# A change to a kernel

A Trainium2 kernel in raw Bass. Each change is traced through the code before it is run; then its result is given, and at the end why.

## The inputs

From the reference program:

~~~python
D_MODEL = 1024
BATCH = 1
SEQ = 256
DEPTH = 2
MEM_LEN = 256
MIX_WIDTH = D_MODEL
HG_WIDTH = MIX_WIDTH // 2
HG_HEADS = 4
HG_DK = HG_WIDTH // HG_HEADS
HG_DV = HG_WIDTH // HG_HEADS
HG_CHUNK = 64
ATT_WIDTH = MIX_WIDTH - HG_WIDTH
ATT_HEADS = 8
ATT_DH = ATT_WIDTH // ATT_HEADS
DILATED_PATTERNS = ((128, 1), (512, 4), (2048, 16))
ROPE_THETA = 10000.0
X_HEADS = 4
X_DH = D_MODEL // X_HEADS
N_GROUPS = 4
EXPERTS_PER_GROUP = 4
N_EXPERTS = N_GROUPS * EXPERTS_PER_GROUP
TOP_K_IN_GROUP = 2
EXPERT_FF = 512
NORM_EPS = 1e-6
IN_PROJ_WIDTH = 4 * HG_WIDTH + 3 * ATT_WIDTH
IN_SPLITS = (HG_WIDTH, 2 * HG_WIDTH, 3 * HG_WIDTH, 4 * HG_WIDTH,
             4 * HG_WIDTH + ATT_WIDTH, 4 * HG_WIDTH + 2 * ATT_WIDTH)
kernel_name = 'hybrid_hgrn2_dilated_attn_hmoe'
F32 = jnp.float32
_drawn_inputs = setup_inputs
def setup_inputs(seed: int = 0) -> dict:
    key = jax.random.key(seed)
    ks = jax.random.split(key, 24)
    def w(k, shape, fan_in):
        return jax.random.normal(k, shape, F32) * (fan_in ** -0.5)
    def gain(k, shape):
        return 1.0 + 0.02 * jax.random.normal(k, shape, F32)
    return {
        'x': jax.random.normal(ks[0], (BATCH, SEQ, D_MODEL), F32),
        'mem': jax.random.normal(ks[1], (BATCH, MEM_LEN, D_MODEL), F32),
        'positions': (jnp.arange(SEQ, dtype=jnp.int32)[None, :]
                      + jax.random.randint(ks[2], (BATCH, 1), 0, 4096, dtype=jnp.int32)),
        'norm_mix': gain(ks[3], (DEPTH, D_MODEL)),
        'w_in': w(ks[4], (DEPTH, D_MODEL, IN_PROJ_WIDTH), D_MODEL),
        'hg_lower_bounds': 1.0 + 0.1 * jax.random.normal(ks[5], (DEPTH, HG_WIDTH), F32),
        'hg_out_norm': gain(ks[6], (DEPTH, HG_WIDTH)),
        'w_out': w(ks[7], (DEPTH, MIX_WIDTH, D_MODEL), MIX_WIDTH),
        'norm_cross': gain(ks[8], (DEPTH, D_MODEL)),
        'norm_mem': gain(ks[9], (DEPTH, D_MODEL)),
        'wq_x': w(ks[10], (DEPTH, D_MODEL, D_MODEL), D_MODEL),
        'wkv_x': w(ks[11], (DEPTH, D_MODEL, 2 * D_MODEL), D_MODEL),
        'wo_x': w(ks[12], (DEPTH, D_MODEL, D_MODEL), D_MODEL),
        'norm_ffn': gain(ks[13], (DEPTH, D_MODEL)),
        'w_router_group': w(ks[14], (DEPTH, D_MODEL, N_GROUPS), D_MODEL),
        'w_router_expert': w(ks[15], (DEPTH, D_MODEL, N_EXPERTS), D_MODEL),
        'w_gate': w(ks[16], (DEPTH, N_EXPERTS, D_MODEL, EXPERT_FF), D_MODEL),
        'w_up': w(ks[17], (DEPTH, N_EXPERTS, D_MODEL, EXPERT_FF), D_MODEL),
        'w_down': w(ks[18], (DEPTH, N_EXPERTS, EXPERT_FF, D_MODEL), EXPERT_FF),
        'norm_final': gain(ks[19], (D_MODEL,)),
    }
def setup_inputs(seed=0):
    import zlib
    import numpy as np
    out = dict(_drawn_inputs(seed))
    spreads = {}
    factors = {'norm_cross': 4.041, 'norm_mem': 3.051, 'norm_final': 2.844}
    for name, (base, spread) in spreads.items():
        noise = np.random.default_rng([zlib.crc32(name.encode()), seed]).standard_normal(out[name].shape)
        drawn = base * np.exp(spread * noise) if base else spread * noise
        out[name] = __import__('jax').numpy.asarray(drawn.astype(out[name].dtype))
    for name, factor in factors.items():
        out[name] = (out[name] * factor).astype(out[name].dtype)
    return out
~~~

## The kernel

This version passes the check below. Parts that the changes do not touch are left out, as marked.

~~~python
import math
from contextlib import ExitStack
import numpy as np
import concourse.bass as bass
from concourse import mybir
P = 128
ALU = mybir.AluOpType
ACT = mybir.ActivationFunctionType
F32 = mybir.dt.float32
I32 = mybir.dt.int32
BF16 = mybir.dt.bfloat16
AX = mybir.AxisListType.X
D = 1024
C = D // P
T = 256
M = T // P
DEPTH = 2
HG_HEADS = 4
# ... lines 19 to 22 left out
N_GROUPS = 4
N_EXPERTS = 16
FF = 512
W = 512
# ... lines 27 to 32 left out
UNITS = ["k0", "k1", "v0", "v1", "hf", "hq", "hi", "av", "hg", "aq", "ak", "o0", "o1", "q0", "q1", "p0", "p1"]
SUMS, Q_SUMS, P_SUMS = "sums", "qsums", "psums"
ALL_SUMS = (SUMS, Q_SUMS, P_SUMS)
SAME_SLOT = {P_SUMS: Q_SUMS}
SUMS_AFTER = {"av": SUMS, "q1": Q_SUMS, "p1": P_SUMS}
KV_UNITS = 4
TOP, HALF, QUARTER = 7, P // 2, P // 4
PAIRS = N_EXPERTS // 2
FIRST_SEVENTHS = [("m1", "A"), ("m2", "D")]
BETWEEN = [[("m6", "D"), ("m5", "D")], [("m7", "D"), ("m3", "D")], [("hg0", "D")], [("hg1", "D")],
           [("aq0", "D")], [("aq1", "D")], [("ak0", "D")], [("ak1", "D")]]
def job_list():
    quarters = [(m, c) for m in range(M) for c in range(2)]
    jobs = [(f"t1_{m}{c}", "D") for m, c in quarters]
    jobs += [(f"{name}{k}", "A") for name in ("hf", "hq") for k in range(2)]
    jobs += FIRST_SEVENTHS
    for j, some in enumerate(BETWEEN):
        jobs += some + [(f"lev{j}_{m}", "D") for m in range(M)]
    jobs += [("m4", "D")] + [(f"{name}{m}", "A") for name in ("qT", "kT") for m in range(M)]
    jobs += [("cross", "D")]
    jobs += [(f"hp{m}", "D") for m in range(M)]
    jobs += [(f"s{k}", "D") for k in range(6)] + [(f"t2_{m}", "A") for m in range(M)]
    jobs += [(f"et{k}", "DA"[k % 2]) for k in range(6)]
# ... lines 56 to 63 stand in the diff
    return jobs + [("rank", "D")]
JOBS = job_list()
NAMES = [n for n, _ in JOBS]
NJ = len(JOBS)
EMPTIER = dict(JOBS)
NTH = {n: sum(w == EMPTIER[n] for _, w in JOBS[:i + 1]) for i, (n, _) in enumerate(JOBS)}
EMPTIED = {w: sum(x == w for _, x in JOBS) for w in "AD"}
FIRST_ROWS = (0, 1)
OPENED_AT = {"wo00": "et0", "wo10": "et0", "wo01": "et2", "wo11": "et2", "p_2": "t5_00"}
ONTO = {"q_6": "q_1", "q_7": "q_6", "q_4": "q_7", "q_3": "q_5", "p_6": "p_1", "p_4": "p_7", "p_3": "p_5"}
def bank_plan(more):
    bank_of, before, free, begun = {}, {}, [(i % 8, None) for i in range(1, 9)], set()
    def begin(name):
        begun.add(name)
        bank_of[name], before[name] = free.pop(0)
    for name in NAMES + more:
        for early, at in OPENED_AT.items():
            if at == name:
                begin(early)
        if name in more:
            free.sort(key=lambda bank: bank[0] in FIRST_ROWS)
        if name in ONTO:
            bank_of[name], before[name] = bank_of[ONTO[name]], ONTO[name]
        elif name not in begun:
# ... lines 88 to 92 left out
LAST_USE = {"hf": "hf1", "hq": "hq1", "hi": "m4", "av": "m3", SUMS: "m5", "aq": "aq1", "ak": "ak1", "hg": "hg1",
            "o0": "wo01", "o1": "wo11", "q0": "q_3", "q1": "q_4", Q_SUMS: "q_5", "p0": "p_2", "p1": "p_3", P_SUMS: "p_4"}
EXPERT_UNITS = [(p, s) for p in range(PAIRS) for s in range(6)]
def unit_places():
# ... lines 97 to 107 left out
    for layer, key, slot in order:
        if slot in ALL_SUMS:
            slot = places[layer, slot][0]
        elif slot is None:
# ... lines 112 to 124 left out
DENSE_JOBS = 20
# ... lines 126 to 154 left out
def trunk(nc, x_in, mem_in, pos_in, inv_in, gains_in, og_in, w_mix, w_router, w_experts, nf_in, out):
    ctx = ExitStack()
    with ctx:
# ... lines 158 to 164 left out
        hT = sb("hT", [P, C, T])
        keys = sb("keys", [P, 2, C, T])
# ... lines 167 to 172 left out
        work = sb("work", [P, 4, HG_HEADS * T])
        S = late[:, 2 * M * W:3 * M * W].rearrange("p (m a t) -> p m a t", m=M, a=HG_HEADS)
        PT = sb("PT", [P, 3, ATT_HEADS, P])
        S01 = PT[:, 2, 0:HG_HEADS, :]
# ... lines 177 to 179 left out
        lev = sb("lev", [P, 8, P])
# ... lines 181 to 192 left out
        before = sb("before", [P, P], BF16)
        ones = sb("ones", [P, P], BF16)
        chosen = sb("chosen", [P, M, N_EXPERTS], BF16)
        Q = work[:, 0, :].rearrange("p (a t) -> p a t", a=HG_HEADS)
        K = work[:, 1, :].rearrange("p (a t) -> p a t", a=HG_HEADS)
        F = work[:, 2, :].rearrange("p (a t) -> p a t", a=HG_HEADS)
        TOT = work[:, 3, :].rearrange("p (a t) -> p a t", a=HG_HEADS)
# ... lines 200 to 220 left out
        banks = [ctx.enter_context(nc.psum_tensor(f"bank{i}", [P, W], F32)) for i in range(8)]
        loaded = [[sem(f"loaded{s}_{half}") for half in range(2)] for s in range(SLOTS + 3)]
        last_loaded = [[sem(f"last_loaded{s}_{c}") for c in range(4)] for s in range(2, 6)]
        kv_loaded, kv_done, kv_emptied = sem("kv_loaded"), sem("kv_done"), sem("kv_emptied")
# ... lines 225 to 238 left out
        job_done = sem("job_done")
        empt = {"A": sem("emptied_by_scalar"), "D": sem("emptied_by_vector")}
# ... lines 241 to 302 left out
        def unit(name, L=0):
            return slot_view(PLACES[L, name][0]).rearrange("p (c n) -> p c n", c=C)
# ... lines 305 to 307 left out
        def wait_free(eng, L, key, half=1):
            slot, _, had = PLACES[L, key]
            if had is None or slot >= SLOTS and had[0] != L:
                if slot >= SLOTS:
                    wait_job(eng, L, {LATE: "ap1", KEYS: "sx11", WORK: "pt11"}[slot])
# ... lines 313 to 317 left out
            elif old in UNITS[:KV_UNITS]:
# ... lines 319 to 321 left out
        def later(view, j):
            h = 1 << (j - 1)
            return view.rearrange("p (b u i) -> p b u i", u=2, i=h)[:, :, 1, :]
# ... lines 325 to 327 left out
        final_gain = lev[:, :, :].rearrange("p a t -> p (a t)")
        router = og[:, 0:C * (N_GROUPS + N_EXPERTS)].rearrange("p (c n) -> p c n", c=C)
        kv_unit = late[:, 0:C * W].rearrange("p (c n) -> p c n", c=C)
# ... lines 331 to 337 left out
        def rows_block(m, k):
            return hT[:, 4 * k:4 * k + 4, m * P:(m + 1) * P]
        def weight_block(L, name, k):
            return unit(name, L)[:, 4 * k:4 * k + 4, :]
# ... lines 342 to 366 left out
        sloti = wsm[:, 220:224].bitcast(I32)
        base16 = wsm[:, 224:240]
        mostf = wsm[:, 240:241]
        most = wsm[:, 241:242].bitcast(I32)
# ... lines 371 to 375 left out
        rowsT = [hT[:, :, 0:P], hT[:, :, P:T]]
# ... lines 377 to 391 left out
        def either_way(eng, L, routed, dense, routed_first=None, routed_last=None, dense_first=None, dense_last=None):
# ... lines 393 to 410 left out
        def _(sp):
            for m in range(M):
                sp.dma_start(E[:, m * D:(m + 1) * D], mem_in[m * P:(m + 1) * P, :]).then_inc(mem_loaded[m], 16)
            def load_half(slot, src, half):
                n = C * W // 2
# ... lines 416 to 419 left out
            for L in range(DEPTH):
# ... lines 421 to 430 left out
                for i, key in enumerate(EXPERT_UNITS):
# ... lines 432 to 437 left out
                    elif had == (L, (0, 1)):
                        continue
                    elif last(L) and key[0] >= PAIRS // 2:
# ... lines 441 to 449 left out
                        else:
                            for c in range(4):
                                for each in two:
                                    part = slice(c * D, (c + 1) * D)
# ... lines 454 to 458 left out
        def _(pe):
# ... lines 460 to 477 left out
            def project(L, name, lhs, m, w):
                b = open_bank(L, name)
                for c in range(C):
                    last = nc.tensor.matmul(b[:, :], lhs[:, c, m * P:(m + 1) * P], w[:, c, :], start=(c == 0), stop=(c == C - 1))
                close(last)
            def project_T(L, name, rhs, w, n2, halves=()):
                b = open_bank(L, name)
                for k in range(2):
                    for c in range(C):
                        if halves and k == 0 and c % 4 == 0:
                            wait_emptied(pe, L, halves[c // 4])
                        last = nc.tensor.matmul(b[:, k * T:(k + 1) * T], w[:, c, (n2 + k) * P:(n2 + k + 1) * P],
                                                rhs[:, c, :], start=(c == 0), stop=(c == C - 1))
                close(last)
            def halves_of(k, steps):
                lo, hi = 2 * steps[0] - k * C, 2 * steps[-1] + 2 - k * C
                return range(max(lo, 0), max(min(hi, C), 0))
            def kv_job(j, b, w, memory, chunks=range(C), parts=None):
                for k in range(2 if j < 4 else 1):
                    for c in halves_of(k, chunks) if j < 4 else chunks:
                        if parts and k == 0 and c % 4 == 0:
                            parts(c // 4)
                            if c == 4 and j == 0:
                                pe.wait_ge(mem_gained, 4)
                        if j < 4:
                            n = (2 * (j % 2) + k) * P
                            last = nc.tensor.matmul(b[:, k * T:(k + 1) * T], w[:, c, n:n + P], memory[:, c, :], start=(c == 0), stop=(c == C - 1))
                        else:
                            last = nc.tensor.matmul(b[:, :], memory[:, c, (j % 2) * P:(j % 2 + 1) * P], w[:, c, :], start=(c == 0), stop=(c == C - 1))
                if chunks[-1] == C - 1:
                    last.then_inc(kv_done, 1)
            def next_kv(j, b, chunks=range(C)):
                pe.wait_ge(kv_loaded, 16 * (j // 2 + 1))
                kv_job(j, b, kv_unit, memT, chunks)
            pe.wait_ge(ident_done, 2)
            for _ in range(14):
                nc.tensor.matmul(banks[0][:, 0:P], ident[:, :], ident[:, :], start=True, stop=True)
            memrow = E[:, 0:M * D].rearrange("p (m d) -> p m d", m=M)
            for m in range(M):
                pe.wait_ge(mem_scaled, m + 1)
                for c2 in range(2):
                    b = banks[4 + 2 * m + c2]
                    for k, s in enumerate(by_columns(memrow, m, c2)):
                        last = nc.tensor.transpose(b[:, k * P:(k + 1) * P], s, ident[:, :])
                    last.then_inc(mem_tr, 1)
# ... lines 523 to 535 stand in the diff
                if sums_read:
                    sums_read()
                for m in range(M):
# ... lines 539 to 545 stand in the diff
                        project_T(L, f"{name}{k}", hT, unit(name, L), 2 * k, ("t1_10", "t1_11") if (name, k) == ("hf", 0) else ())
                def rows_by(name):
                    wait_unit(L, name[:2])
                    project(L, name, hT, int(name[2]), unit(name[:2], L))
                def seventh(name):
                    rows_at, sums_at, weights, weights_at = {
                        "m1": (rows_block(0, 0), 0, weight_block(L, "hi", 0), 0), "m2": (rows_block(0, 1), 0, weight_block(L, "hi", 1), 0),
                        "m5": (token_sums(0), 1, weight_block(L, SUMS, 0), 1), "m6": (token_sums(1), 2, weight_block(L, SUMS, 1), 2),
                        "m7": (token_sums(2), 3, weight_block(L, "av", 0), 3), "m3": (token_sums(3), 4, weight_block(L, "av", 1), 0),
                        "m4": (rows_block(1, 1), 0, weight_block(L, "hi", 0), 7)}[name]
                    if name in ("m1", "m2"):
                        wait_loaded(pe, L, "hi", int(name[1]) - 1)
                    if name == "m3":
                        wait_unit(L, "av")
                    if sums_at:
                        pe.wait_ge(token_sum, 4 * L + sums_at)
                    if weights_at:
                        pe.wait_ge(weight_sum, 7 * L + weights_at)
                    b = open_bank(L, name)
                    for c in range(4):
                        last = nc.tensor.matmul(b[:, :], rows_at[:, c, :], weights[:, c, :], start=(c == 0), stop=(c == 3))
# ... lines 567 to 569 left out
                for j, some in enumerate(BETWEEN):
# ... lines 571 to 573 left out
                        else:
                            rows_by(name)
                    if j == 0:
                        pe.wait_ge(f_done, 2 * L + 2)
                        wait_emptied(pe, L, "hq1")
                    if j == TOP:
                        pe.wait_ge(q_done, 16 * L + 2 * j)
                        pe.wait_ge(k_done, 14 * L + 2 * (j - 1))
                        tops = [open_bank(L, f"lev{j}_{m}") for m in range(M)]
                        for a in range(HG_HEADS):
                            for m, b in enumerate(tops):
                                last = nc.tensor.matmul(b[HALF * m:HALF * (m + 1), a * HALF:(a + 1) * HALF], K[:, a, m * P:m * P + HALF],
                                                        Q[:, a, m * P + HALF:(m + 1) * P], start=True, stop=True)
                                if a + 1 == HG_HEADS:
                                    close(last)
                        continue
                    for m in range(M):
                        if j >= 1:
                            pe.wait_ge(q_done, 16 * L + 2 * (j - 1) + m + 1)
                        if j >= 2:
                            pe.wait_ge(k_done, 14 * L + 2 * (j - 2) + m + 1)
# ... lines 595 to 606 stand in the diff
                    for m in range(M):
                        pe.wait_ge(rot_done, 4 * L + 2 * w + m + 1)
                        rr = rot[:, (2 * w + m) * W:(2 * w + m + 1) * W]
                        transposes(L, f"{name}{m}", [rr[:, k * P:(k + 1) * P] for k in range(4)])
                pe.wait_ge(q_done, 16 * L + 16)
                pe.wait_ge(k_done, 14 * L + 14)
                b = open_bank(L, "cross")
                for a in range(HG_HEADS):
                    last = nc.tensor.matmul(b[:, a * P:(a + 1) * P], K[:, a, 0:P], Q[:, a, P:T], start=True, stop=True)
                close(last)
                wait_emptied(pe, L, "lev7_1")
                wait_emptied(pe, L, "m4")
                for m in range(M):
                    if m:
                        wait_emptied(pe, L, "cross")
                    b = open_bank(L, f"hp{m}")
                    for a in range(HG_HEADS):
                        o = b[:, a * P:(a + 1) * P]
                        last = nc.tensor.matmul(o, S[:, m, a, :], hi[:, m, a * P:(a + 1) * P], start=True, stop=(m == 0))
                        if m:
                            last = nc.tensor.matmul(o, S01[:, a, :], hi[:, 0, a * P:(a + 1) * P], start=False, stop=True)
# ... lines 628 to 642 left out
                def shares_T(k):
# ... lines 644 to 646 left out
                    else:
                        jb, h0 = k % 2, 4 * (k // 4)
                        src = [E[:, D + (h0 + i) * T + jb * P:D + (h0 + i) * T + (jb + 1) * P] for i in range(4)]
# ... lines 650 to 663 left out
                def rows_out(name, n, m, chunks):
                    w = unit(f"{name[0]}{n}", L)
                    for c in chunks:
                        last = nc.tensor.matmul(held[name[1:], n, m][:, :], hT[:, c, m * P:(m + 1) * P], w[:, c, :], start=(c == 0), stop=(c == C - 1))
# ... lines 668 to 692 left out
                for i, (n, m) in enumerate(outputs):
                    if i == 0:
# ... lines 695 to 697 left out
                        close(rows_out("owo", n, m, range(6, C)))
                    else:
                        close(rows_out("owo", n, m, range(4, C)))
                def q_seventh(name):
                    rows_at, sums_at, weights, weights_at = {
# ... lines 703 to 705 left out
                        "q_4": (rows_block(1, 1), 0, weight_block(L, "q1", 0), 4)}[name]
# ... lines 707 to 730 left out
                        h = 2 * g + i
                        for k in range(2):
                            last = nc.tensor.matmul(b[:, i * T:(i + 1) * T], QxT[:, 2 * h + k, m * P:(m + 1) * P],
                                                    KT[:, 2 * h + k, :], start=(k == 0), stop=(k == 1))
                    close(last)
                def memory_weights(g):
                    pe.wait_ge(px_scaled, 4 * L + 2 * g + 2)
                    for jb in range(2):
                        transposes(L, f"pt{g}{jb}", [Px[:, m, 2 * g + i, jb * P:(jb + 1) * P] for i in range(2) for m in range(M)])
                def memory_values(g):
                    wait_emptied(pe, L, f"pt{g}1")
                    for h in (2 * g, 2 * g + 1):
                        b = open_bank(L, f"px{h}")
                        for half in range(2):
                            n = h * T + half * P
                            for jb in range(2):
                                last = nc.tensor.matmul(b[:, half * T:(half + 1) * T], Vx[:, jb, n:n + P],
                                                        PTx[:, jb, h, :, :].rearrange("p m t -> p (m t)"), start=(jb == 0), stop=(jb == 1))
                        close(last)
                memory_scores(0, 1, "q_7")
# ... lines 751 to 758 stand in the diff
                    rows_at, sums_at, weights, weights_at = {
                        "p_1": (rows_block(1, 0), 0, weight_block(L, "p0", 0), 0), "p_2": (rows_block(1, 1), 0, weight_block(L, "p0", 1), 0),
                        "p_5": (token_sums(0), 2, weight_block(L, P_SUMS, 0), 1), "p_6": (token_sums(1), 3, weight_block(L, P_SUMS, 1), 2),
                        "p_7": (token_sums(2), 1, weight_block(L, "p1", 0), 3), "p_3": (token_sums(3), 4, weight_block(L, "p1", 1), 0),
                        "p_4": (rows_block(0, 1), 0, weight_block(L, "p0", 0), 4)}[name]
                    if name == "p_1":
                        wait_loaded(pe, L, "p0", 0)
                        wait_emptied(pe, L, "px0")
                        wait_emptied(pe, L, "px1")
                    if sums_at:
                        pe.wait_ge(p_token_sum, 4 * L + sums_at)
                    if weights_at:
                        pe.wait_ge(p_weight_sum, 4 * L + weights_at)
                    b = open_bank(L, name) if chunks[0] == 0 else bank(name)
                    for c in chunks:
                        last = nc.tensor.matmul(b[:, :], rows_at[:, c, :], weights[:, c, :], start=(name not in ONTO and c == 0),
                                                stop=(c == 3), skip_group_check=(name in ONTO))
                    if chunks[-1] == 3:
                        close(last)
                NR = N_GROUPS + N_EXPERTS
# ... lines 779 to 782 left out
                def logits(m):
# ... lines 784 to 786 left out
                    for c in range(C):
                        if c % 4 == 0:
                            wait_emptied(pe, L, f"t5_{m}{c // 4}")
                        for i in range(2):
                            part = slice(HALF * i, HALF * (i + 1))
                            last = nc.tensor.matmul(b[part, 0:NR], hT[:, c, m * P + HALF * i:m * P + HALF * (i + 1)], router[:, c, :],
                                                    start=(c == 0), stop=(c == C - 1))
# ... lines 794 to 814 left out
                def router_kv(i, chunks=range(C)):
                    if L + 1 < DEPTH:
                        name = f"router_kv{i}"
                        if chunks[0] == 0:
# ... lines 819 to 821 left out
                        next_kv(i, banks[BANK[name]], chunks)
# ... lines 823 to 826 left out
                def keep_busy():
                    if L + 1 == DEPTH:
                        wait_emptied(pe, L, BANK_BEFORE["router_kv0"])
                        nc.tensor.matmul(banks[BANK["router_kv0"]][:, :], ident[:, :], hT[:, 0:2, :], start=True, stop=True)
# ... lines 831 to 842 left out
                router_kv(0, range(6, C))
                router_kv(1)
                def fill(p, s, quarters=range(4)):
                    for q in quarters:
                        if L + 1 == DEPTH and p + 1 == PAIRS and s >= 2:
                            pe.wait_ge(last_loaded[s - 2][q], 16)
                        elif q % 2 == 0:
# ... lines 850 to 854 left out
                def gate_up(p):
                    for g in range(2):
                        for c in range(C):
                            if g == 0 and c % 4 == 0:
                                pe.wait_ge(r_rowsT[L], 2 * p + 1 + c // 4)
                            for b2 in range(2):
# ... lines 861 to 863 left out
                                last = nc.tensor.matmul(banks[2 + g][b2 * CAP:(b2 + 1) * CAP, :], rows_T_of(p)[:, c, b2 * CAP:(b2 + 1) * CAP],
                                                        w, start=(c == 0), stop=(c == C - 1))
                            if p == 0 and g == 0 and c == C // 2 - 1:
# ... lines 867 to 938 left out
                def dense(p):
                    n4 = 4 * p + 4
                    for b2 in range(2):
                        for s in (b2, 2 + b2):
                            fill(p, s)
                            w = expert_unit(p, s).rearrange("p (c n) -> p c n", c=C)
                            for m in range(M):
                                if s < 2:
                                    pe.wait_ge(d_act[L], n4 + 2 * b2)
                                for c in range(C):
                                    last = nc.tensor.matmul(banks[(0 if s < 2 else 2) + m][:, :], hT[:, c, m * P:(m + 1) * P],
                                                            w[:, c, :], start=(c == 0), stop=(c == C - 1))
# ... lines 951 to 984 left out
        def _(act):
# ... lines 986 to 999 left out
            with nc.allow_non_contiguous_dma(reason="small vectors, once"):
                act.dma_start(early[:, 0:M].bitcast(I32), pos_in.rearrange("(m p) -> p m", p=P)).then_inc(angles_loaded, 16)
# ... lines 1002 to 1005 left out
            act.dma_start(by_slot.rearrange("(g p) d -> p g d", p=P), S[:, :, :, :].rearrange("p m a t -> p (m a t)").unsqueeze(1).to_broadcast([P, PAIRS, D]))\
# ... lines 1007 to 1024 left out
            for L in range(DEPTH):
# ... lines 1026 to 1028 left out
                def empty(name, dst, func=ACT.Copy, scale=1.0, view=None):
                    wait_job(act, L, name)
                    src = bank(name)[:, :] if view is None else view
                    nc.scalar.activation(dst, src, func, scale=scale).then_inc(empt["A"], 1)
# ... lines 1033 to 1041 left out
                def load_kv(u):
                    act.dma_start(late[:, 0:C * W], w_mix[L + 1, u, :, :]).then_inc(kv_loaded, 16)
# ... lines 1044 to 1057 left out
                for k in range(2):
                    empty(f"hq{k}", Q[:, 2 * k:2 * k + 2, :], view=halves(f"hq{k}"))
# ... lines 1060 to 1072 left out
                for m in range(M):
                    empty(f"t2_{m}", hT[:, 0:4, m * P:(m + 1) * P], view=bank(f"t2_{m}")[:, :].rearrange("p (c t) -> p c t", c=4))
                act.dma_start(og[:, 0:C * (N_GROUPS + N_EXPERTS)], w_router[L, :, :]).then_inc(router_loaded, 16)
# ... lines 1076 to 1086 left out
                empty("ap1", hT[:, 6:8, :], view=halves("ap1"))
# ... lines 1088 to 1096 left out
                for k, (g, m) in enumerate(SX_ORDER):
                    if k == 2:
                        empty("q_4", q_block(L, 1, 1), view=q_found("q_4"))
# ... lines 1100 to 1104 left out
                    last.then_inc(empt["A"], 1)
                for h in (1, 3):
                    empty(f"px{h}", hT[:, 2 * h:2 * h + 2, :], view=halves(f"px{h}"))
# ... lines 1108 to 1172 left out
        def _(pool):
# ... lines 1174 to 1177 left out
            nc.gpsimd.iota(PT[:, 0, 0, :].bitcast(I32), pattern=[[1, P]], base=P, channel_multiplier=-1)
            nc.gpsimd.iota(PT[:, 1, 0, :].bitcast(I32), pattern=[[1, P]], base=0, channel_multiplier=0)
            nc.gpsimd.iota(PT[:, 1, 1, :].bitcast(I32), pattern=[[0, P]], base=0, channel_multiplier=1).then_inc(iota_done, 1)
# ... lines 1181 to 1189 left out
            nc.gpsimd.memset(S[:, :, :, :], 0.0).then_inc(zeroed, 1)
# ... lines 1191 to 1200 left out
            for l in range(1, DEPTH):
                nc.gpsimd.tensor_tensor(memT[:, :, :], memT[:, :, :], gains[:, l, 16:24].unsqueeze(2).to_broadcast([P, C, T]), ALU.mult)\
                  .then_inc(memg_done, 1)
            for L in range(DEPTH):
# ... lines 1205 to 1211 left out
                if L:
                    pool.wait_ge(kv_done, 8 * L + 8)
                    nc.gpsimd.memset(S[:, :, :, :], 0.0).then_inc(late_reset, 1)
# ... lines 1215 to 1236 left out
                for j in range(7):
                    h = 1 << j
                    tj = [F] + tots
                    for m in range(M):
                        kv = K[:, :, m * P:(m + 1) * P].rearrange("p a (b u i) -> p a b u i", u=2, i=h)[:, :, :, 0, :]
                        tv = tj[j][:, :, m * (P // h):(m + 1) * (P // h)].rearrange("p a (b u) -> p a b u", u=2)[:, :, :, 1]
                        wait_job(pool, L, f"lev{j + 1}_{m}")
                        nc.gpsimd.tensor_tensor(kv, kv, tv.unsqueeze(3).to_broadcast([P, HG_HEADS, P // (2 * h), h]), ALU.mult)\
# ... lines 1245 to 1249 left out
                for m in range(M):
                    pool.wait_ge(hms_done, 2 * L + m + 1)
                    root(hrs[:, m, :], hss[:, m, :], P, HG_HEADS).then_inc(hrs_done, 1)
# ... lines 1253 to 1268 left out
        def _(dve):
# ... lines 1270 to 1281 left out
            for m in range(M):
                for c2 in range(2):
                    dve.wait_ge(mem_tr, 2 * m + c2 + 1)
                    V.tensor_tensor(hT[:, 4 * c2:4 * c2 + 4, m * P:(m + 1) * P],
                                    banks[4 + 2 * m + c2][:, :].rearrange("p (c t) -> p c t", c=4),
                                    gains[:, 0, 16 + 4 * c2:20 + 4 * c2].unsqueeze(2).to_broadcast([P, 4, P]), ALU.mult)\
# ... lines 1288 to 1295 left out
            link(V.tensor_copy(posf, early[:, 0:M].bitcast(I32)))
# ... lines 1297 to 1320 left out
            dif, fi, pi = (PT[:, 0, 0, :].bitcast(I32), PT[:, 1, 0, :].bitcast(I32), PT[:, 1, 1, :].bitcast(I32))
            tmp = PT[:, 2, 0, :].bitcast(I32)
# ... lines 1323 to 1345 left out
            V.tensor_scalar(lev[:, 0, :], dif, float(P), None, ALU.is_equal)
            for j in range(7):
                link(V.tensor_scalar(tmp, fi, j, None, ALU.logical_shift_right))
                link(V.tensor_scalar(lev[:, j + 1, :], tmp, 1.0, None, ALU.is_equal))
                link(V.tensor_tensor(lev[:, j + 1, :], lev[:, j + 1, :], ge, ALU.mult))
# ... lines 1351 to 1366 left out
            for L in range(DEPTH):
                def emptied(ins):
                    ins.then_inc(empt["D"], 1)
                def rows_T(t, m, g0):
                    for c2 in range(2):
                        wait_job(dve, L, f"{t}_{m}{c2}")
                        emptied(V.tensor_tensor(hT[:, 4 * c2:4 * c2 + 4, m * P:(m + 1) * P],
                                                bank(f"{t}_{m}{c2}")[:, :].rearrange("p (c t) -> p c t", c=4),
                                                gains[:, L, g0 + 4 * c2:g0 + 4 * c2 + 4].unsqueeze(2).to_broadcast([P, 4, P]), ALU.mult))
# ... lines 1376 to 1392 left out
                for a in range(HG_HEADS):
# ... lines 1394 to 1396 left out
                V.tensor_scalar(K[:, :, :].rearrange("p a t -> p (a t)"), Fall, -1.0, 1.0, ALU.mult, ALU.add).then_inc(f_done, 1)
                dve.wait_ge(og_loaded, 16 * L + 16)
                def rotate(w, m):
# ... lines 1400 to 1404 left out
                    cs = cosT[:, m, :].unsqueeze(1).unsqueeze(1).to_broadcast([P, ATT_HEADS, 2, 32])
                    sn = sinT[:, m, :].unsqueeze(1).unsqueeze(1).to_broadcast([P, ATT_HEADS, 2, 32])
                    V.tensor_tensor(r, t, cs, ALU.mult)
                    emptied(V.tensor_tensor(b, t, sn, ALU.mult))
# ... lines 1409 to 1411 left out
                def gate(m):
# ... lines 1413 to 1417 left out
                    emptied(V.tensor_tensor(g, g, og[:, :], ALU.mult))
                dve.wait_ge(tot_done, 6 * L + 6)
                tj = [F] + tots
                emptied(add_seventh("m2", hi[:, 0, :], hi[:, 0, :], "m1"))
                for j, some in enumerate(BETWEEN):
# ... lines 1423 to 1425 left out
                    elif name[:2] == "hg":
                        gate(int(name[2]))
                    elif name == "m6":
                        emptied(add_seventh("m6", hi[:, 1, :], hi[:, 1, :], "m1"))
                        emptied(add_seventh("m5", av[:, 0, :], hi[:, 1, :], "m6"))
                    elif name == "m7":
                        add_seventh("m7", av[:, 1, :], av[:, 0, :], "m5")
                        emptied(add_seventh("m7", hi[:, 1, :], hi[:, 1, :], "m6"))
                        emptied(add_seventh("m3", av[:, 0, :], av[:, 0, :], "m7"))
                    if L == 0 and j == 0:
                        dve.wait_ge(rows_zeroed, 16)
                    if L and j == 0:
                        dve.wait_ge(late_reset, L)
                    for m in range(M):
                        wait_job(dve, L, f"lev{j}_{m}")
                        found = bank(f"lev{j}_{m}")
                        if j == TOP:
                            emptied(V.tensor_copy(S[0:HALF, m, :, HALF:P], found[HALF * m:HALF * (m + 1), 0:HG_HEADS * HALF].rearrange("p (a t) -> p a t", t=HALF)))
                        elif j:
                            h = 1 << (j - 1)
                            for i in range(2):
                                rows, cols = slice(HALF * i, HALF * (i + 1)), slice(HALF * i, HALF * (i + 1))
                                into = S[rows, m, :, cols].rearrange("p a (b u i) -> p a b u i", u=2, i=h)[:, :, :, 1, :]
                                mask = later(lev[rows, j, cols], j).bitcast(I32).unsqueeze(1).to_broadcast([HALF, HG_HEADS, QUARTER // h, h])
# ... lines 1450 to 1457 stand in the diff
                        else:
                            h = 1 << (j - 1)
                            qv = Qm.rearrange("p a (b u i) -> p a b u i", u=2, i=h)[:, :, :, 1, :]
                            tv = tj[j - 1][:, :, m * (P // h):(m + 1) * (P // h)].rearrange("p a (b u) -> p a b u", u=2)[:, :, :, 0]
                            V.tensor_tensor(qv, qv, tv.unsqueeze(3).to_broadcast([P, HG_HEADS, P // (2 * h), h]), ALU.mult)\
                             .then_inc(q_done, 1)
                        dve.wait_ge(q_done, 16 * L + 2 * j + m + 1)
                emptied(add_seventh("m4", hi[:, 1, :], hi[:, 1, :], "m7"))
                wait_job(dve, L, "cross")
                emptied(V.tensor_copy(S01[:, :, :], bank("cross")[:, :].rearrange("p (a t) -> p a t", t=P)))
                for m in range(M):
                    dve.wait_ge(hsq_done, 2 * L + m + 1)
                    V.tensor_reduce(hss[:, m, :], rot[:, m * W:(m + 1) * W].rearrange("p (h v) -> p h v", v=P), AX, ALU.add).then_inc(hms_done, 1)
                    emptied(V.tensor_tensor(gg[:, m, :], bank(f"hp{m}")[:, :], gg[:, m, :], ALU.mult))
                for m in range(M):
                    wait_emptied(dve, L, f"hp{m}")
                    dve.wait_ge(hrs_done, 2 * L + m + 1)
                    yh = gg[:, m, :].rearrange("p (h v) -> p h v", v=P)
                    V.tensor_tensor(yh, yh, hrs[:, m, :].unsqueeze(2).to_broadcast([P, HG_HEADS, P]), ALU.mult).then_inc(y_done, 1)
                def score_part(k):
# ... lines 1478 to 1482 left out
                def score_max(k):
# ... lines 1484 to 1486 left out
                    if SCORES[k][0]:
                        V.tensor_tensor(e[:, :, 0:P], src[:, :, 0:P], bias10[:, :].unsqueeze(1).to_broadcast([P, nh, P]), ALU.add)
                    last = V.tensor_tensor(e[:, :, n - P:n], src[:, :, n - P:n], bias0[:, :].unsqueeze(1).to_broadcast([P, nh, P]), ALU.add)
                    emptied(last)
                    wait_emptied(dve, L, f"s{k}")
                    V.tensor_reduce(nmx[:, at:at + nh], e, AX, ALU.max, negate=True).then_inc(max_done, 1)
                def score_share(k):
# ... lines 1494 to 1497 left out
                    V.tensor_tensor(e, e, rd.unsqueeze(2).to_broadcast([P, nh, n]), ALU.mult).then_inc(shares_done, 1)
# ... lines 1499 to 1505 left out
                for k in (0, 2, 4):
                    wait_job(dve, L, f"et{k}")
                    emptied(V.tensor_copy(shares_to(k), bank(f"et{k}")[:, :].rearrange("p (h t) -> p h t", t=P)))
                wait_job(dve, L, "ap0")
                emptied(V.tensor_copy(hT[:, 4:6, :], bank("ap0")[:, :].rearrange("p (a t) -> p a t", t=T)))
# ... lines 1511 to 1526 left out
                def add_out(n, m):
                    wait_job(dve, L, f"wo{n}{m}")
                    xv = x[:, m, n * W:(n + 1) * W]
                    emptied(V.tensor_tensor(xv, bank(f"wo{n}{m}")[:, :], xv, ALU.add))
# ... lines 1531 to 1552 left out
                def q_sum(name, m, n, ready):
                    wait_emptied(dve, L, ready)
                    wait_job(dve, L, name)
                    emptied(V.tensor_tensor(q_block(L, m, n), q_found(name), q_block(L, m, n), ALU.add))
# ... lines 1557 to 1567 left out
                def memory_max(g, m):
                    wait_job(dve, L, f"sx{g}{m}")
                    mv = xmx[:, m, 2 * g:2 * g + 2]
                    link(V.tensor_reduce(mv, bank(f"sx{g}{m}")[:, :].rearrange("p (h s) -> p h s", s=T), AX, ALU.max, negate=True))
                    V.tensor_scalar(mv, mv, X_DH ** -0.5, None, ALU.mult).then_inc(xmax_done, 1)
                def memory_share(g, m):
                    wait_emptied(dve, L, f"sx{g}{m}")
                    rd = xrd[:, m, 2 * g:2 * g + 2]
                    link(V.reciprocal(rd, xden[:, m, 2 * g:2 * g + 2]))
                    px = Px[:, m, 2 * g:2 * g + 2, :]
                    V.tensor_tensor(px, px, rd.unsqueeze(2).to_broadcast([P, 2, T]), ALU.mult).then_inc(px_scaled, 1)
                def memory_kept(g):
                    for jb in range(2):
                        wait_job(dve, L, f"pt{g}{jb}")
                        emptied(V.tensor_copy(PTx[:, jb, 2 * g:2 * g + 2, :, :],
                                              bank(f"pt{g}{jb}")[:, :].rearrange("p (h m t) -> p h m t", h=2, t=P)))
                def values_kept(h):
                    wait_job(dve, L, f"px{h}")
                    emptied(V.tensor_copy(hT[:, 2 * h:2 * h + 2, :], bank(f"px{h}")[:, :].rearrange("p (a t) -> p a t", t=T)))
                memory_max(0, 1)
                memory_max(0, 0)
# ... lines 1589 to 1596 stand in the diff
                memory_kept(1)
                wait_emptied(dve, L, "px0")
                wait_emptied(dve, L, "px1")
                p_tokens(1, token_sums(2), rows_block(1, 0), rows_block(0, 0), ALU.subtract)
                def p_sum(name, *parts):
                    wait_job(dve, L, name)
                    for m, n in parts:
                        xv = x[:, m, n * W:(n + 1) * W]
                        last = V.tensor_tensor(xv, bank(name)[:, :], xv, ALU.add)
                    emptied(last)
                p_sum("p_1", (1, 0))
                values_kept(2)
                wait_emptied(dve, L, "px2")
                wait_emptied(dve, L, "px3")
                p_tokens(2, token_sums(0), rows_block(0, 0), rows_block(0, 1), ALU.add)
                p_tokens(3, token_sums(1), token_sums(0), rows_block(1, 0), ALU.subtract)
                p_tokens(4, token_sums(3), rows_block(1, 1), token_sums(1), ALU.subtract)
                p_sum("p_7", (0, 1))
                p_weights(4, p11, p21, pt2)
                wait_emptied(dve, L, "p_7")
                p_sum("p_6", (0, 1), (0, 0), (1, 1))
                wait_emptied(dve, L, "p_6")
                p_sum("p_5", (0, 1))
                def choose(m):
                    wait_job(dve, L, f"rt{m}")
                    found = bank(f"rt{m}")[:, 0:N_GROUPS + N_EXPERTS]
                    link(V.tensor_copy(pad8[:, m, 0:N_GROUPS], found[:, 0:N_GROUPS]))
# ... lines 1624 to 1628 left out
                    emptied(V.tensor_tensor(elog[:, m, :].rearrange("p (g e) -> p g e", e=4),
                                            found[:, N_GROUPS:].rearrange("p (g e) -> p g e", e=4),
                                            oneg[:, m, :].unsqueeze(2).to_broadcast([P, N_GROUPS, 4]), ALU.add))
# ... lines 1632 to 1635 left out
                    link(V.tensor_tensor(one2[:, m, :, :], io16.unsqueeze(1).to_broadcast([P, 2, N_EXPERTS]),
                                         idxf[:, m, 0:2].unsqueeze(2).to_broadcast([P, 2, N_EXPERTS]), ALU.is_equal))
# ... lines 1638 to 1644 left out
                emptied(V.tensor_tensor(rank[:, 0, :], base16, bank("rank0")[:, 0:N_EXPERTS], ALU.add))
                p_sum("p_3", (1, 1))
                def slots(m):
                    link(V.tensor_tensor(pick[:, m, :, :], one2[:, m, :, :], rank[:, m, :].unsqueeze(1).to_broadcast([P, 2, N_EXPERTS]), ALU.mult))
# ... lines 1649 to 1661 left out
                V.tensor_tensor(e2.unsqueeze(2), top8[:, :, 1:2], top8[:, :, 0:1], ALU.subtract).then_inc(lmax_done, 1)
# ... lines 1663 to 1665 left out
                emptied(V.tensor_tensor(rank[:, 1, :], top16, bk[:, 0:N_EXPERTS], ALU.subtract))
# ... lines 1667 to 1677 left out
                def rows_transposed(p, c2, job):
                    dve.wait_ge(r_jobs[L], job)
                    V.tensor_tensor(rows_T_of(p)[:, 4 * c2:4 * c2 + 4, :], banks[c2][:, :].rearrange("p (c t) -> p c t", c=4),
                                    gains[:, L, 24 + 4 * c2:28 + 4 * c2].unsqueeze(2).to_broadcast([P, 4, P]), ALU.mult).then_inc(r_rowsT[L], 1)
# ... lines 1682 to 1694 left out
                def routed(p):
# ... lines 1696 to 1710 left out
                    for half in range(2):
                        part = slice(half * W // 2, (half + 1) * W // 2)
# ... lines 1713 to 1728 left out
                def dense(p):
                    inner = Chain(dve, d_chain[L], DENSE_LINKS * p + 2)
                    jobs = DENSE_JOBS * p
                    for b2 in range(2):
                        for m in range(M):
# ... lines 1734 to 1738 left out
                            dve.wait_ge(d_jobs[L], jobs + 10 * b2 + 2 + m + 1)
                            V.scalar_tensor_tensor(actb_of[L][:, m, :], banks[2 + m][:, :], rstd[:, m:m + 1], g, ALU.mult, ALU.mult).then_inc(d_act[L], 1)
                        if b2:
                            for done in ((12,) if p == 0 else ()) + (12, 14):
                                taken(d_jobs[L], jobs + done)
                        for m in range(M):
                            for n in range(2):
                                dve.wait_ge(d_jobs[L], jobs + 10 * b2 + 4 + 3 * m + 1 + n + 1)
# ... lines 1747 to 1749 left out
                    taken(d_jobs[L], jobs + 20)
# ... lines 1751 to 1757 left out
            for m in range(M):
                dve.wait_ge(rstd_done, 6 * DEPTH + m + 1)
                for n in range(2):
                    part = slice(n * W, (n + 1) * W)
# ... lines 1762 to 1767 left out
def _mix_units(w_in, wkv, w_out, wq, wo):
    at = {"hq": (w_in, 0), "hf": (w_in, 1), "hi": (w_in, 2), "hg": (w_in, 3), "aq": (w_in, 4), "ak": (w_in, 5), "av": (w_in, 6),
          "k0": (wkv, 0), "k1": (wkv, 1), "v0": (wkv, 2), "v1": (wkv, 3), "o0": (w_out, 0), "o1": (w_out, 1),
# ... lines 1771 to 1773 left out
def kernel(**inputs):
# ... lines 1775 to 1782 left out
    norms = norms.reshape(4, DEPTH, C, P).transpose(3, 1, 0, 2).reshape(P, DEPTH, 4 * C)
    bounds = a.pop("hg_lower_bounds").reshape(DEPTH, HG_HEADS, P).transpose(2, 0, 1)
# ... lines 1785 to 1787 left out
    experts = [_chunked(a.pop(name)).reshape(DEPTH * N_EXPERTS, P, C * W) for name in ("w_gate", "w_up", "w_down")]
# ... lines 1789 to 1796 left out
~~~

## The check

Each version is built for the chip and then run in the instruction-level simulator with its race detector on. The run must end, and the outputs must be finite and agree with the reference within bounds. A version can fail by a data race, a semaphore race, a deadlock, NaN or inf, wrong values, a read of memory that it has not written, or a refusal by the build. The simulator fills memory that was never written with NaN and refuses most reads of bytes that still belong to an earlier tile.

## Change 1, to the kernel above

~~~diff
--- before.py
+++ after.py
@@ -56,8 +56,8 @@
     jobs += [("ap0", "D"), ("ap1", "A")]
     jobs += [(f"wo{n}{m}", "D") for m in range(M) for n in range(2)]
     jobs += [("t3_00", "D"), ("t3_01", "D"), ("q_1", "A"), ("t3_10", "D"), ("t3_11", "D"), ("q_2", "D"), ("q_6", "A"), ("q_5", "A"), ("q_7", "D"), ("q_3", "D"), ("sx01", "A"), ("sx00", "A"),
-             ("q_4", "A"), ("sx10", "A"), ("sx11", "A")]
-    jobs += [(f"pt0{jb}", "D") for jb in range(2)] + [("px0", "D"), ("px1", "A")]
+             ("q_4", "A"), ("sx10", "A")]
+    jobs += [(f"pt0{jb}", "D") for jb in range(2)] + [("sx11", "A"), ("px0", "D"), ("px1", "A")]
     jobs += [(f"pt1{jb}", "D") for jb in range(2)] + [("p_1", "D"), ("px2", "D"), ("px3", "A")]
     jobs += [(f"p_{i}", "D") for i in (7, 6, 5, 4)]
     jobs += [("t5_00", "D"), ("t5_01", "D"), ("p_2", "D"), ("rt0", "D"), ("rank0", "D"), ("p_3", "D"), ("t5_10", "D"), ("t5_11", "D"), ("rt1", "D")]
@@ -523,13 +523,15 @@
             pe.wait_ge(mem_gained, 3)
             def layers_from(L, sums_read=None):
                 if L == 0:
-                    for j in range(8):
+                    for j in range(7):
                         if j == 4:
                             pe.wait_ge(mem_kept, 4)
                         kv_job(j, banks[j], unit(UNITS[j // 2]), hT, parts=lambda half: wait_loaded(pe, L, UNITS[j // 2], half))
                 def last_values(chunks):
                     if L:
                         kv_job(7, banks[0], kv_unit, memT, chunks)
+                    else:
+                        kv_job(7, banks[7], unit("v1"), hT, chunks)
                 if L:
                     pe.wait_ge(kv_loaded, 64)
                 last_values(range(5))
@@ -539,7 +541,10 @@
                     pe.wait_ge(normed, 6 * L + m + 1)
                     for c2 in range(2):
                         transposes(L, f"t1_{m}{c2}", by_columns(xs, m, c2))
-                    last_values(range(5, 6) if m == 0 else range(6, C))
+                        if (m, c2) == (0, 1):
+                            last_values(range(5, 6))
+                        elif (m, c2) == (1, 1 if L else 0):
+                            last_values(range(6, C))
                 for name in ("hf", "hq"):
                     wait_unit(L, name)
                     for k in range(2):
@@ -595,12 +600,10 @@
                         b = open_bank(L, f"lev{j}_{m}")
                         for a in range(HG_HEADS):
                             for i in range(2):
-                                if j:
-                                    last = nc.tensor.matmul(b[HALF * i:HALF * (i + 1), a * QUARTER:(a + 1) * QUARTER], K[:, a, m * P + HALF * i:m * P + HALF * (i + 1)],
-                                                            later(Q[:, a, m * P + HALF * i:m * P + HALF * (i + 1)], j), start=True, stop=True)
-                            if j == 0:
-                                last = nc.tensor.matmul(b[:, a * P:(a + 1) * P], K[:, a, m * P:(m + 1) * P],
-                                                        Q[:, a, m * P:(m + 1) * P], start=True, stop=True)
+                                own = slice(m * P + HALF * i, m * P + HALF * (i + 1))
+                                n = QUARTER if j else HALF
+                                last = nc.tensor.matmul(b[HALF * i:HALF * (i + 1), a * n:(a + 1) * n], K[:, a, own],
+                                                        later(Q[:, a, own], j) if j else Q[:, a, own], start=True, stop=True)
                         close(last)
                 seventh("m4")
                 for w, name in enumerate(("qT", "kT")):
@@ -751,8 +754,8 @@
                 memory_scores(0, 0, "q_3")
                 q_seventh("q_4")
                 memory_scores(1, 0, "q_2")
+                memory_weights(0)
                 memory_scores(1, 1, "q_4")
-                memory_weights(0)
                 memory_values(0)
                 memory_weights(1)
                 def p_seventh(name, chunks=range(4)):
@@ -1450,8 +1453,11 @@
                                 copied = V.copy_predicated(into, mask, found[rows, 0:HG_HEADS * QUARTER].rearrange("p (a b i) -> p a b i", a=HG_HEADS, i=h))
                             emptied(copied)
                         else:
-                            emptied(V.copy_predicated(S[:, m, :, :], lev[:, j, :].bitcast(I32).unsqueeze(1).to_broadcast([P, HG_HEADS, P]),
-                                                      found[:, :].rearrange("p (a t) -> p a t", t=P)))
+                            for i in range(2):
+                                own = slice(HALF * i, HALF * (i + 1))
+                                copied = V.copy_predicated(S[own, m, :, own], lev[own, 0, own].bitcast(I32).unsqueeze(1).to_broadcast([HALF, HG_HEADS, HALF]),
+                                                           found[own, 0:HG_HEADS * HALF].rearrange("p (a t) -> p a t", t=HALF))
+                            emptied(copied)
                         Qm = Q[:, :, m * P:(m + 1) * P]
                         if j == 0:
                             V.tensor_tensor(Qm, Qm, F[:, :, m * P:(m + 1) * P], ALU.mult).then_inc(q_done, 1)
@@ -1589,8 +1595,8 @@
                 memory_share(0, 1)
                 memory_share(0, 0)
                 memory_max(1, 0)
+                memory_kept(0)
                 memory_max(1, 1)
-                memory_kept(0)
                 memory_share(1, 0)
                 memory_share(1, 1)
                 values_kept(0)
~~~

### Trace

**Step 1. The hunks.**
- `job_list`: "sx11" moves behind "pt00" and "pt01". This touches the bank plan, job numbers and NTH counts.
- `layers_from` for L == 0: kv job 7 leaves the loop and goes to `last_values` in `banks[7]` with `unit("v1")` and `hT`, in three pieces.
- The t1 loop: pieces 5 and 6..7 move inside the `c2` loop. The last piece comes after t1_10 in layer 0 and after t1_11 otherwise.
- PE level 0: eight 64x64 products per m replace four 128x128 ones.
- PE: `memory_weights(0)` comes before `memory_scores(1, 1, "q_4")`.
- DVE level 0: two `copy_predicated` of [64, 4, 64].
- DVE: `memory_kept(0)` comes before `memory_max(1, 1)`.

**Step 2. Job order against PE order.** PE now issues sx10, pt00, pt01, sx11, px0, px1. The list reads sx10, pt00, pt01, sx11, px0, px1, so the job numbers match. Scalar's order was q_4, sx10, sx11, px1 and is unchanged. Vector's order was pt00, pt01, px0 and is unchanged. NTH holds per engine.

**Step 3. Banks.** `bank_plan` pops in name order; lines 88 to 92, which free banks, are left out. Taking a bank as freed at its last user, number the pops from t3_00: t3_00 b0, t3_01 b1, q_1 b2, t3_10 b3, t3_11 b4, q_2 b5, q_5 b6, sx01 b7, sx00 b0, sx10 b1. Then pt00 gets b3 (after t3_10), pt01 b4 (after t3_11), and sx11 b5 (after q_2). All three predecessors are emptied before the scores they feed. Next come px0 b6, px1 b7, pt10 b0, pt11 b2, p_1 b1, px2 b3, px3 b4, p_7 b5 after sx11. Three consecutive pops are permuted, so px0 onward has the same queue of banks. `BANK["router_kv0"]` stays put.

**Step 4. Can the sx11 move form a cycle?** PE at pt00 waits `px_scaled` for 4L+2. Those two increments are `memory_share(0, 1)` and `memory_share(0, 0)`, which need only sx01 and sx00 emptied. DVE reaches them before `memory_max(1, 0)`, and that waits on sx10, issued earlier on PE. DVE then waits pt00 and pt01, which PE has issued without needing sx11. PE's sx11 names "q_4", which scalar empties at `k == 2`, before it handles sx10. DVE's max(1,1) then raises `xmax_done` to its fourth value, still in the order (1,0), (1,1). SX_ORDER's text is not shown, but its relation to these two is unchanged. There is no cycle.

**Step 5. What did pt01's completion used to imply?** `memory_kept(0)` waits for pt00 and pt01 and writes PTx. Formerly these jobs came after sx11 on PE, so the write came after the sx11 reads of QxT and KT. Now PTx may be written while sx11 reads. Does PTx share bytes with QxT or KT? KT frees at "sx11" and `work` at "pt11", while px jobs read PTx after pt11. So PTx is not in `work`, and its storage outlives the keys region's release, so it is not there either. An overlap with QxT would require the declaration of PTx, which is left out. No printed line shows one.

**Step 6. kv job 7, data.** j = 7 reads `memory[:, c, 128:256]` of hT, and hT is overwritten by `rows_T("t1", ...)`. t1_00 and t1_01 write columns 0:128. Only j = 6 and the key jobs read those, all issued before t1_00. t1_10 writes chunks 0..3 of columns 128:256; kv 7 has issued chunks 0..5 before that job. Chunks 6 and 7 are issued after t1_10 and read chunks that t1_10's emptying does not touch. t1_11 writes chunks 4..7 and its transposes are issued after the final piece. The Trainium skill's tensor engine page states that matmuls start and complete in program order, so t1_11's increment follows the last read. The choice `1 if L else 0` closes exactly this hazard. In layer 1 kv 7 reads memT, so the later place is harmless.

**Step 7. Loads, flags and counts of kv 7.** Job 6 uses `UNITS[3]` = "v1" and waits both halves, so the missing `parts` leaves nothing unloaded. Start is at c = 0 only, stop at c = 7; the intervening transposes go to banks 1, 2 and 3. Bank 7 is first popped by hq0: the free list begins 1..7, 0, and t1 takes 1..4, hf 5 and 6. `last.then_inc(kv_done, 1)` fires once, for chunks ending at 7. The eighth count remains.

**Step 8. Does kv 7 now wait on something behind itself?** Its last piece stands behind `normed` of 1 and 2 and behind opening banks 1, 2 and 3. If a consumer waits `kv_done` 8 before producing `normed` 2, or if the opening of bank 1 asks for all eight emptyings, PE hangs. The opener (460 to 477) and the emptying and norm lines are left out. DVE taking kv 7 before t1_00 would be harmless, since t1_00..t1_10 need no t1 bank back. Layer 1 already finishes kv 7 behind t1_11, but layer 0 has a separate prelude. This remains an open risk, with no printed line showing the cycle. A slot reload that waits `kv_done` 8 also needs x, whose load is not printed.

**Step 9. Level 0 products.** For m = 1, i = 1, `own` is 192:256. K gives 64 output rows, written to partitions 64:128, columns a*64. Q gives 64 columns, so four heads fill 256 columns. `later` is evaluated only for j nonzero, avoiding a negative shift. The two halves lie in different quadrants; each start clears bits only in its own quadrants, and heads there are single matmuls with no accumulation to lose.

**Step 10. Level 0 copy.** `lev[:, 0, :]` is `is_equal` on the difference P, with the iota base P and multiplier -1: the diagonal. Diagonal entries lie only in the two equal-half blocks, so dropping off-diagonal blocks loses nothing. `S[own, m, :, own]`, the mask and `found[own, 0:256]` are each [64, 4, 64]. S and mask both start at partition 0 or 64, one quadrant together. PSUM supplies just one tensor. Columns 256:512 are not read. `emptied(copied)` rides on the second copy, after both reads in Vector's FIFO. The off-diagonal of S keeps its memset zeros, and level 7 writes its own quarter. The identity for the bank's release count is one increment per job, as before.

**Step 11. Weighing.** Every shown value, count and order agrees. The riskiest new access is kv 7's late read of hT, closed by placing the last piece before t1_11. Residual risks are the unseen normed/kv emptying order (a hang) and PTx's storage (a race). The forecast is a pass, with the hang as the leading alternative.

Verdict before the run: it passes the check (chance of passing: 77 in 100).

### Result

The version passed the check.

## Why change 1 passed

A near version failed with a data race:

~~~text
RaceCondition: Single-core race (core 0)
WRITE(hT) without proper synchronization with prior op READ(hT) which is PE instruction #142, but this WRITE is only synchronized with PE instructions through #141.
Prior Instruction I-607 :  PE Matmult out=[dt.float32@bank7_set:[[512, 128], [1, 512]]] in=[dt.float32@ring_set+15872:[[28672, 128], [1, 512]], dt.float32@hT_set+1920:[[2048, 128], [1, 128]]] start_tensor_calc=False stop_tensor_calc=True tile_size=(128, 128) tile_position=(0, 0)  update:S[kv_done]++1
[cut]
~~~

From that version to this one:

~~~diff
--- before.py
+++ after.py
@@ -544,6 +544,6 @@
                         if (m, c2) == (0, 1):
                             last_values(range(5, 6))
-                        elif m and (c2 or L == 0):
-                            last_values(range(6, C) if L else range(6 + c2, 7 + c2))
+                        elif (m, c2) == (1, 1 if L else 0):
+                            last_values(range(6, C))
                 for name in ("hf", "hq"):
                     wait_unit(L, name)
~~~

The easiest place to break was the last chunk of layer 0's kv job 7. It now runs among the t1 jobs and reads the tokens 128:256 of `hT`, which `rows_T` overwrites four chunks at a time, as t1_10 and then t1_11 are done. Chunks 0 to 4 go before t1_00, chunk 5 after t1_01, and `elif (m, c2) == (1, 1 if L else 0):` puts chunks 6 and 7 after t1_10. Emptying t1_10 writes only chunks 0 to 3. Emptying t1_11 writes chunks 4 to 7, and it waits for a PE job issued after the last kv matmul. By the Trainium skill's tensor engine page, matmuls complete in program order, so that wait covers the read.

The near version used `range(6 + c2, 7 + c2)` in layer 0, so chunk 7 followed the t1_11 transposes. Its message shows the `Matmult` into `bank7` reading `hT_set+1920`, which is 7 * 256 + 128, with the `kv_done` increment. The write is synchronized only through PE #141, one instruction short of #142. The write is likely the emptying of t1_11, since the message does not name that instruction. The rule comes from the message: a write by one engine must be synchronized with every earlier read of those bytes by another engine.

The trace in hindsight. The forecast was right. Step 6 decided it: it placed the last piece before t1_11 and followed the writes chunk by chunk. One statement there is false: "Only j = 6 and the key jobs read those". Job 4 also reads columns 0:128, since `(j % 2) * P` is 0 for it; it too is issued before t1_00, so the conclusion stands. Step 3 assumed the bank-freeing lines, step 5 inferred PTx's storage, and step 8 left the waits of the opener and the emptying open; all three rested on left-out lines. The pass settles the hang doubt of step 8 and, for the simulator's race check, the PTx doubt of step 5. Neither was run on a chip.

To carry over. When an accumulation is split and interleaved with jobs whose emptying overwrites its input, check for each chunk that its last read is issued before the job whose completion releases the write of that chunk.
